# A change to a kernel

A Trainium2 kernel in raw Bass. Each change is traced through the code before it is run; then its result is given, and at the end why.

## The inputs

From the reference program:

~~~python
D_MODEL = 1024
BATCH = 1
SEQ = 512
DEPTH = 1
DEC_BATCH = 8
DEC_SEQ = 4
PAST_LEN = 2048
PAGE_SIZE = 128
SSM_WIDTH = D_MODEL // 2
SSM_GROUP = 16
SSM_GROUPS = SSM_WIDTH // SSM_GROUP
SSM_STATE = 64
NSA_HEADS = 8
HEAD_DIM = 64
NSA_WIDTH = NSA_HEADS * HEAD_DIM
NSA_KV = 2
NSA_REP = NSA_HEADS // NSA_KV
KV_WIDTH = NSA_KV * HEAD_DIM
BLK = 64
N_SEL = 16
WINDOW = 512
Q_CHUNK = 64
ROT_DIM = HEAD_DIM // 4
ROPE_THETA = 500000.0
MEM_LEN = 256
X_HEADS = 4
X_HEAD_DIM = 128
X_WIDTH = X_HEADS * X_HEAD_DIM
D_FF = 4 * D_MODEL
N_IN = SSM_WIDTH + NSA_WIDTH + 6 * KV_WIDTH + 3 * NSA_HEADS + 2 * D_MODEL
EPS = 1e-6
NEG_INF = -1e30
FORCE_SCORE = 1e4
F32 = jnp.float32
kernel_name = 'hybrid_s5_nsa_decode_step'
~~~

The reference program's inputs, by name, type and shape:

~~~text
x_prompt: float32 [1, 512, 1024]
x_sample: float32 [8, 4, 1024]
cache_nsa_kv: float32 [1, 160, 128, 4, 2, 64]
cache_win_kv: float32 [1, 8, 512, 2, 2, 64]
state_ssm: float32 [1, 8, 32, 64, 2]
cache_mem_kv: float32 [1, 8, 256, 2, 4, 128]
page_table: int32 [8, 16]
mem_prompt: float32 [1, 256, 1024]
g_mix_pre: float32 [1, 1024]
w_in: float32 [1, 1024, 3864]
ssm_lam_re: float32 [1, 32, 64]
ssm_lam_im: float32 [1, 32, 64]
ssm_log_dt: float32 [1, 32]
ssm_b_re: float32 [1, 32, 64, 16]
ssm_b_im: float32 [1, 32, 64, 16]
ssm_c_re: float32 [1, 32, 16, 64]
ssm_c_im: float32 [1, 32, 16, 64]
ssm_d: float32 [1, 512]
w_glu: float32 [1, 512, 512]
b_glu: float32 [1, 512]
cmp_pe_k: float32 [1, 64, 64]
w_cmpk1: float32 [1, 4096, 64]
w_cmpk2: float32 [1, 64, 64]
cmp_pe_v: float32 [1, 64, 64]
w_cmpv1: float32 [1, 4096, 64]
w_cmpv2: float32 [1, 64, 64]
w_br_ssm: float32 [1, 512, 1024]
w_br_nsa: float32 [1, 512, 1024]
w_out: float32 [1, 1024, 1024]
g_mix_post: float32 [1, 1024]
g_x_pre: float32 [1, 1024]
g_mem: float32 [1, 1024]
w_xq: float32 [1, 1024, 512]
w_xk: float32 [1, 1024, 512]
w_xv: float32 [1, 1024, 512]
w_xo: float32 [1, 512, 1024]
g_x_post: float32 [1, 1024]
g_mlp_pre: float32 [1, 1024]
w_up: float32 [1, 1024, 4096]
w_down: float32 [1, 4096, 1024]
g_mlp_post: float32 [1, 1024]
~~~

## The kernel

This version passes the check below. Parts that the changes do not touch are left out, as marked.

~~~python
import math
from contextlib import ExitStack
import numpy as np
import concourse.bass as bass
from concourse import mybir
F32 = mybir.dt.float32
F32R = mybir.dt.float32r
I32 = mybir.dt.int32
ALU = mybir.AluOpType
ACT = mybir.ActivationFunctionType
AX = mybir.AxisListType
P = 128
D = 1024
KD = D // P
TP, DB, DQ = 512, 8, 4
TS = DB * DQ
TOK = TP + TS
HALF = TOK // 2
NT = 5
# ... lines 20 to 27 left out
YROWS = NCH + DB
# ... lines 29 to 33 left out
MEM = 256
# ... lines 35 to 41 left out
NG2 = 2
# ... lines 43 to 50 left out
def constants():
# ... lines 52 to 82 left out
    sp = np.zeros((TS, NG2, P))
    for gg in range(NG2):
# ... lines 85 to 91 left out
def hybrid_decoder_layer(nc, A, O):
# ... lines 93 to 97 left out
    with ctx:
        sems = {}
        def sem(name):
            if name not in sems:
                sems[name] = ctx.enter_context(nc.semaphore(name))
# ... lines 103 to 108 stand in the diff
        upper = ctx.enter_context(nc.sbuf_tensor("upper", [P, ACOLS - ZS], F32))
        page_ids = ctx.enter_context(nc.sbuf_tensor("page_ids", [1, DB * PAGES], I32))
        top = [0]
        def place(cols, at=None):
            if at is None:
                at = top[0]
                top[0] += cols
            assert at + cols <= ACOLS and not at < ZS < at + cols, (at, cols)
            return upper[:, at - ZS:at - ZS + cols] if at >= ZS else arena[:, at:at + cols]
        def place_r(cols, at):
            assert at >= ZS and at + cols <= ACOLS, (at, cols)
# ... lines 120 to 123 left out
        actT = place(KD * TOK).rearrange("p (k t) -> p k t", k=KD)
        RING = 3
        ring = place(RING * 2048).rearrange("p (s c) -> p s c", s=RING)
        att0 = top[0]
# ... lines 128 to 141 left out
        R = top[0]
# ... lines 143 to 151 left out
        psum = ctx.enter_context(nc.psum_tensor("banks", [P, 8, 512], F32))
        def bank(b, cols=512, at=0, rows=P):
            return psum[0:rows, b, at:at + cols]
# ... lines 155 to 214 left out
        YT_BANK = (4, 5, 0, 1)
# ... lines 216 to 257 left out
        assert R + 9216 + 4 * PAGES * 256 <= R + 25920 and R + 26176 <= ACOLS
        HA, HB = slice(0, TP // 2), slice(TP // 2, TOK)
        NA, NB = TP // 2, TOK - TP // 2
        x = place(NT * D, att0).rearrange("p (t c) -> p t c", t=NT)
        gA = [[place(NA, att0 + m * NA) for m in range(KD)], [place(NA, R + 2048 + m * NA) for m in range(KD)]]
        gB = [[place(NB, att0 + at) for at in (2048, 2336, 2624, 3840, 4128, 4416, 4704, 2912)],
              [place(NB, at) for at in (att0 + 3200, att0 + 3488)] + [place(NB, R + 4096 + m * NB) for m in range(6)]]
        assert 3488 + NB <= 3840 and 4704 + NB <= 5 * D and KD * NA <= 2 * D
# ... lines 266 to 275 stand in the diff
        xj = place(D, ACT0 + 2048)
        gP2 = consts[:, _C["causal"][0]:_C["causal"][0] + D]
        assert _C["causal"][0] + D <= CW
# ... lines 279 to 281 left out
        gP = place(D, att0 + 5120)
        gX = place(D, att0 + 6144)
        qz = place(DB * XH * 32, att0 + 7168).rearrange("p (b h c) -> p b h c", b=DB, h=XH)
        qxT = place(XH * TOK, att0 + 8192).rearrange("p (h t) -> p h t", h=XH)
        px = place(2 * 1024, att0 + 10368).rearrange("p (s h m) -> p s h m", s=2, h=XH)
        kslots = [place(1024, at).rearrange("p (m c) -> p m c", m=2) for at in (att0 + 12416, R + 6400, R + 7424)]
        yTA = place(KD * NA, R + 2048).rearrange("p (k t) -> p k t", k=KD)
        yTB = place(KD * NB, R + 4096).rearrange("p (k t) -> p k t", k=KD)
        kv_slots = [R + 4096, R + 5120, R + 2048, R + 3072]
        kxsT = [place(1024, at).rearrange("p (h m) -> p h m", h=XH) for at in kv_slots]
        vslots = [place(1024, at).rearrange("p (m c) -> p m c", m=2) for at in kv_slots] + kslots + \
            [place(1024, att0 + 7168).rearrange("p (m c) -> p m c", m=2)]
        ss = place(512, R + 8448).rearrange("p (s m) -> p s m", s=2)
        assert att0 + 12416 + 1024 <= R and R + 8448 + 512 <= F0
        hid0 = place(32 * TOK, att0 + 5120).rearrange("p (k t) -> p k t", k=32)
        assert att0 + 5120 + 32 * TOK <= F0
# ... lines 298 to 315 left out
        chunks = []
# ... lines 317 to 365 left out
        for kind in ("xoA", "xqB"):
# ... lines 367 to 382 left out
        index = {name: i for i, (name, _) in enumerate(chunks)}
        arrived, _n = [], [0] * RING
        for i, (_, parts) in enumerate(chunks):
            _n[i % RING] += 16 * len(parts)
            arrived.append(_n[i % RING])
        BC_IN = 38 * 16
        w_sem = [sem(f"weights_{s}") for s in range(RING)]
        units = [("in", m) for m in range(15)] + [("gate", m) for m in EARLY] + [("glu", m) for m in range(4)]
        units += [("gate", m) for m in range(16) if m not in EARLY]
        unit = {name: i for i, name in enumerate(units)}
        GATES = unit[("gate", 15)] + 1
# ... lines 394 to 398 left out
        branch_at = {name: i for i, name in enumerate(branches)}
        merges = [(name[2], m) for name, m in branches if name[:2] == "bn"]
        merge_at = {name: i for i, name in enumerate(merges)}
        late = [("outA", m) for m in range(8)] + branches[BR0:] + [("xqA", m) for m in range(4)]
# ... lines 403 to 405 left out
                 ("SPV", 0), ("upA", 5), ("SPV", 1), ("upA", 6), ("upA", 7)]
        late += [("xoB", m) for m in range(8)] + [("upA", m) for m in range(8, 16)] + [("upB", m) for m in range(12, 16)]
        late += [("upB", m) for m in range(12)]
# ... lines 409 to 416 stand in the diff
            if kind[:2] == "up":
                return split_at[("upB", m // 2) if kind == "upB" and m < 12 else ("up", m // 2)]
            return split_at[(kind, m // (4 if kind[:2] == "xo" else 2))]
        last_unit = {}
        for name in late:
# ... lines 422 to 436 stand in the diff
                return (sem("late_mm"), late_at[name] + 1) if name in late_at else (sem("lin_done"), GATES + branch_at[name] + 1)
            per = 4 if kind == "glu" else 2
            return sem("lin_done"), unit[(kind, min(per * c + per - 1, 14) if kind == "in" else per * c + per - 1)] + 1
        squares = [("mem", 0), ("mem", 1)]
# ... lines 441 to 443 left out
        square_at = {name: i for i, name in enumerate(squares)}
# ... lines 445 to 449 left out
        def pair_bank(name):
            return 4 + 2 * (turns.index(name) % 2)
        up_order = [name for name in late if name[0] in ("upA", "upB")]
        projs = [name for name in late if name[0][:2] in ("ou", "xo")]
        proj_at = {name: i for i, name in enumerate(projs)}
# ... lines 455 to 476 left out
        assert PAIRS[SC_AT][0] == 0
# ... lines 478 to 482 left out
        once = {
            "tensor":
                "vecs_T lam_T h0_T c_T lags_mm lags_T z_mm hfin_T "
                "kx_T so2_T y2_sq",
# ... lines 487 to 496 stand in the diff
        step_of = {n: (f"{e}_steps_done", i + 1) for e, names in once.items() for i, n in enumerate(names.split())}
        signalled = {}
        def step(name):
            return sem(step_of[name][0]), step_of[name][1]
        def signal(ins, name, n=1):
            if name in step_of:
                s, at = step_of[name]
                assert signalled.get(s, 0) == at - 1, (name, signalled)
                signalled[s] = at
                ins.then_inc(sem(s), 1)
            else:
                ins.then_inc(sem(name), n)
# ... lines 509 to 514 left out
            def wait(self):
                self.eng.wait_ge(self.sem, self.n)
        normed = {"mix": 0, "mem": NT}
# ... lines 518 to 530 left out
        def raw_pages(eng, j, known, first, last, arrived):
            if j == 2 or j == 3:
                eng.wait_ge(*step("h_ready"))
            elif j in (0, 1, 6):
                eng.wait_ge(*freed(index[(("gate", 4), ("gate", 5), ("glu", 0))[(0, 1, 6).index(j)]]))
# ... lines 536 to 552 left out
        def sel_pages(eng, gg, kc, known):
            known.update({(gg * 4 + b, p): page for b in range(4)
                          for (_, p), page in known_pages(eng, (gg * 4 + b,), kc * 4, kc * 4 + 4).items()})
            if gg:
                eng.wait_ge(sem("page_values"), 4 * (gg - 1) + kc + 1)
# ... lines 558 to 571 left out
        def _(sp):
            nxt = [0]
            def weights(n=1):
                for _ in range(n):
                    i = nxt[0]
                    nxt[0] += 1
                    if i >= RING:
                        sp.wait_ge(*freed(i - RING))
                    for dst, src in chunks[i][1]:
                        sp.dma_start(dst, src).then_inc(w_sem[i % RING], 16)
# ... lines 582 to 618 left out
            def store_gate(m):
                sp.wait_ge(sem("lin_out"), 2 * (unit[("gate", m)] + 1))
# ... lines 621 to 656 left out
            for gg in range(NG2):
                sel_pages(sp, gg, 0, known)
                if gg == 0:
                    raw_relaid(sp, 4 * CU - 1)
                    weights(3)
                sel_pages(sp, gg, 1, known)
                if gg == 0:
                    sp.wait_ge(*step("prompt_attn_done"))
                else:
                    weights(1)
                for b in range(4):
                    w = win[gg * 4 + b].rearrange("(n p) z g d -> z p n (g d)", p=P)
                    sp.wait_ge(sem("s_mm"), gg * 20 + b + 1)
                    sp.dma_start(keys_page(b, 4), w[0]).then_inc(sem(f"k_win_{b}"), 16)
                for b in range(4):
# ... lines 672 to 678 stand in the diff
            for j in range(2):
                sp.wait_ge(sem(f"gates_out_{j}"), 16 * 3)
# ... lines 681 to 689 stand in the diff
                if b >= 3:
                    sp.wait_ge(sem("kxs_T"), b - 2)
                sp.dma_start(kslots[b % 3], A["cache_mem_kv"][0, b, :, 0].rearrange("(t p) h d -> p t (h d)", p=P))\
                    .then_inc(sem(f"k_win_{b % 3}"), 16)
            def x_again(t):
                if t < 4:
                    sp.dma_start(x[:, t, :], A["x_prompt"][0, t * P:(t + 1) * P, :]).then_inc(sem("mem_in" if t < 2 else "x2_in"), 16)
# ... lines 697 to 701 left out
            weights(index[("outB", 2)] - nxt[0])
# ... lines 703 to 707 left out
            weights(index[("up", 2)] - nxt[0])
# ... lines 709 to 730 left out
        def _(pool):
# ... lines 732 to 740 left out
            pool.wait_ge(sem("tokens_normed"), NT)
# ... lines 742 to 744 left out
            pool.wait_ge(sem("lin_out"), 2 * (unit[("in", 3)] + 1))
# ... lines 746 to 789 left out
            def inverse_rms(n):
                for _ in range(n):
# ... lines 792 to 795 left out
                    pool.tensor_scalar(var2[0:n_rows, e:e + 1], sq2[0:n_rows, e:e + 1], 1.0 / D, EPS, ALU.mult, ALU.add)\
# ... lines 797 to 799 left out
                        .then_inc(sem("inverse_rms"), 1)
            rms_n = [0]
            pool.wait_ge(*step("mhalf_set"))
            pool.wait_ge(sem("sample_pv"), 4 * NG2)
            inverse_rms(2)
            pool.wait_ge(sem("mem_out"), 8)
            mkv = mem_kv_prompt[0, 0].rearrange("(t p) z h d -> z p t (h d)", p=P)
# ... lines 807 to 812 stand in the diff
                pool.wait_ge(sem("squares"), SQ0 + 4 * m + 4)
                for j in range(2):
                    ins = pool.tensor_tensor(ysum, ysq[:, 0] if m == 0 else ysum, ysq[:, j], ALU.add) if m or j else None
# ... lines 816 to 821 left out
                                   mhalf[0:n].to_broadcast([n, c1 - c0]), ALU.pow).then_inc(sem("inverse_rms"), 1)
            pool.wait_ge(sem("mem_stored"), 32)
# ... lines 824 to 826 left out
        def _(pe):
            own = Own(pe, "pe_steps")
            mm = pe.matmul
            def done_unit(name):
                return 2 * (unit[name] + 1)
            def linear(name, lhsT, rhs, K, M=P, last_of=None):
                u = unit[name]
                if u >= 2:
                    pe.wait_ge(sem("lin_out"), 2 * (u - 1))
# ... lines 836 to 845 left out
            def chunk(name, k, n):
                i = index[name]
                pe.wait_ge(w_sem[i % RING], arrived[i])
                return slot(i, k, n)
            def prenorm_T(tag, tiles, b0=4):
                for t in tiles:
                    pe.wait_ge(sem("tokens_normed"), normed[tag] + t + 1)
                    if t >= 2:
                        pe.wait_ge(sem("xT_out"), normed[tag] + t - 1)
                    n = tile_rows(t) if tag != "mem" else P
# ... lines 856 to 865 left out
            def back(m):
                M = P
                pe.wait_ge(sem("lin_out"), done_unit(("in", m)))
# ... lines 869 to 882 left out
            def gates(ms):
                for m in ms:
                    c = chunk(("gate", m // 2), KD, 256)
                    linear(("gate", m), lambda k: c[:, k, (m % 2) * P:(m % 2) * P + P], actT, KD)
            pe.wait_ge(sem("xT_out"), 2)
# ... lines 888 to 891 left out
            pe.wait_ge(sem("xT_out"), NT)
            for m in range(2):
                signal(in_group(m, 1), "lin_done")
            for m in range(2, 15):
                c = chunk(("in", m // 2), KD, 256 if m < 14 else 24)
                if m == 14:
                    u = unit[("in", m)]
                    pe.wait_ge(sem("lin_out"), 2 * (u - 1))
# ... lines 900 to 936 left out
            for n in range(8):
                if n >= 2:
                    pe.wait_ge(sem("m1_out"), n - 1)
                if n == 4:
                    pe.wait_ge(*step("lgs_out"))
# ... lines 942 to 951 left out
            pe.wait_ge(sem("lin_out"), done_unit(("gate", 6)))
# ... lines 953 to 962 left out
            pe.wait_ge(*step("z_out"))
# ... lines 964 to 975 left out
            for q in range(4):
# ... lines 977 to 979 left out
                if q == 3:
                    pe.wait_ge(sem("lin_out"), done_unit(("gate", 10)))
# ... lines 982 to 998 left out
            pe.wait_ge(sem("lin_out"), done_unit(("gate", 11)))
# ... lines 1000 to 1034 left out
            def cmp2(u):
# ... lines 1036 to 1044 left out
                else:
# ... lines 1046 to 1049 left out
                    if first:
                        pe.wait_ge(*step("v_copied"))
# ... lines 1052 to 1054 left out
            pe.wait_ge(sem("lin_out"), done_unit(("glu", 3)))
            for i in range(NPAIR + 3):
# ... lines 1057 to 1099 left out
                if i == NPAIR:
                    pe.wait_ge(sem("cmp_out"), CU)
                    pe.wait_ge(*step("pc_ready"))
# ... lines 1103 to 1105 left out
            pe.wait_ge(*step("blocks_ready"))
# ... lines 1107 to 1112 left out
            pe.wait_ge(*step("prompt_attn_done"))
            for gg in range(NG2):
                if gg:
                    pe.wait_ge(sem("nsa_s_out"), gg)
                pe.wait_ge(*step("gtk_ready"))
                signal(mm(bank(6, 24), C("spread")[0:TS, gg * P:(gg + 1) * P], gtk[0:TS, 4, :], start=True, stop=True),
                       "gs_mm")
                pe.wait_ge(*step("qbd_ready"))
# ... lines 1121 to 1124 left out
                for u in range(5 + 1):
# ... lines 1126 to 1141 left out
                    if u >= 1:
                        n4 = gg * 5 + u - 1
                        pe.wait_ge(sem("kt_out"), 4 * n4 + 4)
                        if n4 == 0:
                            pe.wait_ge(sem("lin_out"), done_unit(("gate", 0)))
# ... lines 1147 to 1183 left out
                def pv(b, p, v, start=False, stop=False):
                    return mm(psum[b * 32:b * 32 + 32, 7, 256:384], p[:, b * 32:b * 32 + 32], v, start=start, stop=stop)
# ... lines 1186 to 1191 left out
                for i in range(PAGES):
                    for b in range(4):
                        ins = pv(b, pT_sel[:, i], kv_pg[:, KV_AT[i // 4], b, i % 4, P:256])
                        if i % 4 == 3 and b == 3:
                            signal(ins, "page_values")
# ... lines 1197 to 1201 left out
                pe.wait_ge(sem("so_out"), gg + 1)
                signal(pe.transpose(bank(7, P, 384), so_sb, ident), "so_T")
                if gg == 0:
# ... lines 1205 to 1227 stand in the diff
                if half == "B" and m in (4, 5):
                    c, k0, c0 = chunk(("bs+bn", 0), KD, 256), 4 * (kind == "bn"), (m - 4) * P
                else:
                    c, k0, c0 = chunk((kind, 2 if half == "B" and m < 4 else m // 4), 4, 512), 0, m % 4 * P
                act = ssmT if kind == "bs" else nsaT
                for k in range(4):
                    ins = mm(bank(b, N), c[:, k0 + k, c0:c0 + P], act[:, k, toks], start=(k == 0), stop=(k == 3))
                return ins
            for v in range(BR0):
                if v in (0, 2):
                    pe.wait_ge(sem("lin_out"), 2 * (GATES - 1 + v // 2))
                elif v >= 4:
                    pe.wait_ge(sem("branch_out"), v - 3)
                signal(branch(*branches[v], branch_bank(v)), "lin_done")
            pe.wait_ge(sem("mem_out"), 8)
# ... lines 1243 to 1261 left out
            def linear3(name, n, c0, K, toks, N, *freed_by):
                b = late_bank(name, *freed_by)
                pe.wait_ge(sem("w_lo"), n + 1)
                hi, lo = w_hi[:, n % 2], w_lo[:, n % 2]
                hi, lo = (w.rearrange("p (k c) -> p k c", k=K)[:, :, c0:c0 + P] for w in (hi, lo))
# ... lines 1267 to 1273 left out
            def out_unit(half, m):
                toks, N = half_of(half)
                if m == 0:
                    pe.wait_ge(sem("a_ready"), 8 if half == "A" else 16)
                linear3(("out" + half, m), split_of("out" + half, m), m % 2 * P, KD, toks, N, sem("proj_out"),
                        proj_at["out" + half, m] + 1)
            def xo_unit(half, m):
                toks, N = half_of(half)
                if m == 0:
                    pe.wait_ge(sem("oT_lo"), 2 if half == "A" else 8)
                linear3(("xo" + half, m), split_of("xo" + half, m), m % 4 * P, 4, toks, N, sem("proj_out"),
                        proj_at["xo" + half, m] + 1)
            def xq_unit(half, m):
                toks, N = half_of(half)
                if m == 0:
                    pe.wait_ge(sem("c_lo"), 2 if half == "A" else 5)
                linear3(("xq" + half, m), split_of("xq" + half, m), m % 2 * P, KD, toks, N, sem("q_out"), m + 1 + 4 * (half == "B"))
# ... lines 1291 to 1310 left out
            def keys_T(b):
                pe.wait_ge(sem(f"k_win_{b % 3}"), 16 * NG2 + 16 * (b // 3 + 1))
# ... lines 1313 to 1317 left out
            def sample_scores(s_):
                b0 = late_bank(("SS", s_), sem("ss_out"), s_ + 1)
                pe.wait_ge(*step("qz_ready"))
# ... lines 1321 to 1329 left out
                b0 = pair(("S", t), sem("px_exp"), 4 * i + 4)
# ... lines 1331 to 1350 left out
            def up_unit(half, m):
                toks, N = half_of(half)
# ... lines 1353 to 1355 left out
                linear3(("up" + half, m), split_of("up" + half, m), m % 2 * P, KD, toks, N, sem("up_out"), i + 1)
# ... lines 1357 to 1443 left out
            pe.wait_ge(*step("spT_out"))
# ... lines 1445 to 1473 left out
            for t in range(STEPS):
# ... lines 1475 to 1478 left out
                if t % 4 == 0:
                    pe.wait_ge(sem("w_lo"), n + 1)
                pe.wait_ge(sem("h_lo"), t + 1)
                hi, lo = (w[:, n % 2].rearrange("p (k c) -> p k c", k=KD) for w in (w_hi, w_lo))
# ... lines 1483 to 1513 left out
        def _(act):
# ... lines 1515 to 1526 left out
            def take(name, f, M=P):
                u = unit[name]
                act.wait_ge(sem("lin_done"), u + 1)
                for h in range(2):
                    signal(f(h, bank(2 * (u % 2) + h, (NA, NB)[h], rows=M), (HA, HB)[h]), "lin_out")
            def by_chunk(m):
                u = unit[("in", m)]
                act.wait_ge(sem("lin_done"), u + 1)
                lo, hi = bank(2 * (u % 2), NA), bank(2 * (u % 2) + 1, NB)
# ... lines 1536 to 1584 left out
            for n in range(8):
# ... lines 1586 to 1589 left out
                ps = bank(YT_BANK[n % 4], 4 * YROWS).rearrange("p (i n) -> p i n", i=4)
# ... lines 1591 to 1614 left out
            for i in range(NPAIR + 2):
# ... lines 1616 to 1635 left out
                if i == SC_AT + 2:
                    act.wait_ge(*step("pc_shifted"))
# ... lines 1638 to 1640 left out
            act.wait_ge(*step("prompt_attn_done"))
            act.wait_ge(sem("kv_stored"), 64)
            nsa_gate(0)
            for gg in range(NG2):
                act.wait_ge(sem("pcs_max"), gg + 1)
                signal(fn(pcs, bank(7, 32), ACT.Exp, bias=sst[:, 0:1], accum_out=sst[:, 1:2]), "pcs_exp")
                for u in range(20):
# ... lines 1648 to 1650 left out
                    signal(fn(keys_page(b, kc), bank(KT_BANKS[b]).rearrange("p (n k) -> p n k", n=4), ACT.Copy), "kt_out")
# ... lines 1652 to 1654 left out
                if gg == 0:
                    act.wait_ge(*step("qbd_ready"))
# ... lines 1657 to 1659 left out
            def square(kind, t, src, junk_, *wait):
                e = squares_n[0]
                squares_n[0] += 1
                assert squares[e] == (kind, t)
                n = tile_rows(t) if kind != "mem" else P
                act.wait_ge(*wait)
# ... lines 1666 to 1683 stand in the diff
                act.wait_ge(sem("merged"), e + 1)
# ... lines 1685 to 1694 stand in the diff
                act.wait_ge(sem("late_mm"), late_at[name] + 1)
                signal(fn((yTA if half == "A" else yTB)[:, m, :], bank(late_at[name] % 2, N), ACT.Copy), "proj_out")
            def q_take(half, m):
                toks, N = half_of(half)
                v = late_at[("xq" + half, m)]
                act.wait_ge(sem("late_mm"), v + 1)
                signal(fn(qxT[:, m, toks], bank(v % 2, N), ACT.Copy, scale=XD ** -0.5), "q_out")
            def y_square(i, t):
                q = NT * i + TILES.index(t)
                n = tile_rows(t)
                b0 = pair_bank((f"y{i}", t))
                square(f"y{i}", t, psum[0:n, b0:b0 + 2, :].rearrange("p b c -> p (b c)"), xj, sem("post_T"), q + 1)
            def x_square(i, t):
                square(f"x{i}", t, x[0:tile_rows(t), t, :], xj, sem("x_new"), NT * i + TILES.index(t) + 1)
            def pre_hi(i, t):
                n = tile_rows(t)
                act.wait_ge(sem("pre_T"), NT * i + TILES.index(t) + 1)
                signal(fn(A_hi[:, :, tok0(t):tok0(t) + n],
                          psum[:, 2:4, :].rearrange("p b (k t) -> p (b k) t", k=4)[:, :, 0:n], ACT.Copy), "c_hi")
            def keys_take(b):
# ... lines 1715 to 1718 left out
                signal(fn(kxsT[b % 4].rearrange("p h m -> p (h m)"), psum[:, b0:b0 + 2, :].rearrange("p b c -> p (b c)"),
                          ACT.Copy), "kxsT_out")
            def scores_take(s_):
                v = late_at[("SS", s_)]
                act.wait_ge(sem("late_mm"), v + 1)
                signal(fn(ss[:, s_, :], bank(v % 2, 256), ACT.Copy), "ss_out")
# ... lines 1725 to 1732 left out
            def heads_hi(t):
                v = late_at[("OT", t)]
                act.wait_ge(sem("late_mm"), v + 1)
                signal(fn(A_hi[:, 0:XH, tok0(t):tok0(t) + P], bank(v % 2).rearrange("p (h t) -> p h t", h=XH), ACT.Copy), "oT_hi")
            def up_take(half, m):
                toks, N = half_of(half)
                v = late_at[("up" + half, m)]
                act.wait_ge(sem("late_mm"), v + 1)
                signal(fn(hid(m)[:, toks], bank(v % 2, N), ACT.Relu), "up_out")
# ... lines 1742 to 1748 stand in the diff
            merged_hi("B", 0)
            x_square(0, 1)
            split_hi(split_at["xqA", 0])
# ... lines 1752 to 1756 left out
            split_hi(split_at["xqA", 1])
# ... lines 1758 to 1760 left out
            split_hi(split_at["outB", 0])
# ... lines 1762 to 1764 left out
            split_hi(split_at["outB", 1])
# ... lines 1766 to 1768 left out
            split_hi(split_at["outB", 2])
# ... lines 1770 to 1827 left out
            act.wait_ge(*step("sp_max"))
# ... lines 1829 to 1881 left out
            for t in range(STEPS + 2):
                if t < STEPS:
                    if t < 16:
                        act.wait_ge(sem("hid_ready"), up_order.index(("upB", 2 * t + 1)) + 1)
# ... lines 1886 to 1900 left out
        def _(dve):
            own = Own(dve, "dve_steps")
            tt, ts, stt, cp = dve.tensor_tensor, dve.tensor_scalar, dve.scalar_tensor_tensor, dve.tensor_copy
# ... lines 1904 to 1922 left out
            def prenorm(tag, src, ntiles, dst, j0, tmp, b0=4, before=None):
                def out(t):
                    n = P if tag == "mem" else tile_rows(t)
                    dve.wait_ge(sem("tokens_T"), normed[tag] + t + 1)
                    g = gain[tag]
                    ins = None
                    for h in range(2):
                        ps = bank(b0 + 2 * (t % 2) + h, 4 * P).rearrange("p (k t) -> p k t", k=4)[:, :, 0:n]
# ... lines 1931 to 1940 left out
                    n = P if tag == "mem" else tile_rows(t)
# ... lines 1942 to 1955 left out
            def setup():
                lre, lim = lr(0), lr(1)
                dve.wait_ge(*step("dt_ready"))
# ... lines 1959 to 1989 left out
                dve.wait_ge(*step("sines"))
# ... lines 1991 to 2113 left out
            for m in range(4, 15):
                dve.wait_ge(sem("back_T"), m - 3)
                M = 24 if m == 14 else P
# ... lines 2117 to 2156 left out
            dve.wait_ge(*step("z_out"))
# ... lines 2158 to 2211 left out
            for m in range(4):
                dve.wait_ge(sem("lin_out"), 2 * (unit[("glu", m)] + 1))
# ... lines 2214 to 2236 left out
            dve.wait_ge(*step("gtk_ready"))
# ... lines 2238 to 2242 left out
            def block_scores(i):
# ... lines 2244 to 2248 left out
                if i == SC_AT + 3:
                    dve.wait_ge(*step("pc_exp"))
# ... lines 2251 to 2326 left out
            for gg in range(NG2):
# ... lines 2328 to 2351 left out
                for u, kc in enumerate(KC_ORDER):
                    dve.wait_ge(sem("s_mm"), gg * 20 + u * 4 + 4)
                    ps = bank(2 + (gg * 5 + u) % 2)
# ... lines 2355 to 2361 left out
                dve.wait_ge(sem("snew_mm"), gg + 1)
# ... lines 2363 to 2379 left out
                for n in range(6):
                    dve.wait_ge(sem("ps_T"), gg * 6 + n + 1)
                    b_ = 4 + (gg * 6 + n) % 2
                    if n < 4:
                        signal(cp(pT_sel[:, n * 4:n * 4 + 4, :].rearrange("p n q -> p (n q)"), bank(b_)), "ps_out")
                    elif n == 4:
                        own(cp(pT_sel[0:TS, 16, :], bank(b_, P, 0, rows=TS)))
                        signal(cp(pT_win[0:TS, 4, :], bank(b_, P, P, rows=TS)), "ps_out")
                    else:
                        signal(cp(pT_win[:, 0:4, :].rearrange("p n q -> p (n q)"), bank(b_)), "ps_out")
                dve.wait_ge(sem("sample_pv"), 4 * (gg + 1))
                signal(cp(so_sb, bank(7, P, 256)), "so_out")
                dve.wait_ge(sem("so_T"), gg + 1)
                for g in range(2):
                    s = slice(g * 64, g * 64 + 64)
                    src = psum[s, 7, 384:512].rearrange("p (b g q r) -> p g r b q", b=4, g=2, q=DQ)[:, g]
                    dst = nsaT[s, :, TP + gg * 16:TP + gg * 16 + 16].rearrange("p r (b q) -> p r b q", q=DQ)
                    ins = cp(dst, src)
                    if g == 0:
                        own(ins)
                signal(ins, "nsa_s_out")
            def inverse_rms(kind, t):
                e = square_at[(kind, t)]
                dve.wait_ge(sem("inverse_rms"), e + 1)
                return rstd2[0:P if kind == "mem" else tile_rows(t), e:e + 1]
# ... lines 2405 to 2410 stand in the diff
                    ps = bank(4 + 2 * t + h).rearrange("p (k t) -> p k t", k=4)
                    ins = tt(mnT[:, 4 * h:4 * h + 4, t * P:(t + 1) * P], ps,
                             bc(gain["mem"][:, 4 * h:4 * h + 4].unsqueeze(2), [P, 4, P]), ALU.mult)
# ... lines 2414 to 2423 stand in the diff
            def merged_lo(half, m):
                e, toks = merge_at[half, m], half_of(half)[0]
                dve.wait_ge(sem("a_hi"), e + 1)
                signal(tt(A_lo[:, m, toks], (gA if half == "A" else gB)[0][m], A_hi[:, m, toks].bitcast(F32), ALU.subtract), "a_ready")
            def branch_take(name, m):
                v, N = branch_at[name, m], half_of(name[2])[1]
                if v < BR0:
                    b = branch_bank(v)
                    dve.wait_ge(sem("lin_done"), GATES + v + 1)
# ... lines 2433 to 2435 left out
                g0, g1 = (g_[m] for g_ in (gA if name[2] == "A" else gB))
                g_ = g0 if name[:2] == "bs" else g1
                signal(tt(g_, bank(b, N), g_, ALU.mult), "branch_out")
# ... lines 2439 to 2447 stand in the diff
            for name in branches[0:8]:
                branch_take(*name)
                if name[0] == "bnA" and name[1]:
                    merged_lo("A", name[1] - 1)
# ... lines 2452 to 2458 stand in the diff
                if e > 4:
                    merged_lo(*merges[e - 1])
            merged_lo("B", 7)
            def post(i, t):
# ... lines 2463 to 2465 left out
                if i == 0:
                    dve.wait_ge(*((sem("mem_in"), 64) if t < 2 else (sem("x2_in"), 48)))
                b0 = pair_bank((f"y{i}", t))
                ps = psum[0:n, b0:b0 + 2, :].rearrange("p b c -> p (b c)")
                link(stt(ps, ps, r, (gP, gP2)[i][0:n, :], ALU.mult, ALU.mult))
                signal(tt(x[0:n, t, :], x[0:n, t, :], ps, ALU.add), "x_new")
            def pre(i, t):
                n, q = tile_rows(t), NT * i + TILES.index(t)
# ... lines 2474 to 2478 left out
            def pre_lo(i, t):
                n, q = tile_rows(t), NT * i + TILES.index(t)
# ... lines 2481 to 2489 left out
            def scale_probs(t):
# ... lines 2491 to 2494 left out
                signal(tt(px[:, i % 2], px[:, i % 2], bc(c.unsqueeze(2), [P, XH, MEM]), ALU.mult), "px_scaled")
            def probs_take(t):
# ... lines 2497 to 2500 left out
                signal(cp(pT2.rearrange("p h m q -> p (h m q)"), psum[:, 2:4, :].rearrange("p b c -> p (b c)")), "pxT_out")
            def heads_lo(t, at):
                v = late_at[("OT", t)]
                dve.wait_ge(sem("oT_hi"), at)
                s = slice(tok0(t), tok0(t) + P)
# ... lines 2506 to 2512 stand in the diff
            branch_take("bsB", 3)
            branch_take("bnB", 0)
# ... lines 2515 to 2519 left out
            split_lo(split_at["xqA", 0])
# ... lines 2521 to 2532 left out
            split_lo(split_at["xqA", 1])
# ... lines 2534 to 2587 left out
            signal(dve.tensor_reduce(sst2[:, 0:2], ss, AX.X, ALU.max, negate=True), "sp_max")
# ... lines 2589 to 2653 left out
            dve.wait_ge(sem("inverse_rms"), SQ0 + 2)
# ... lines 2655 to 2679 left out
~~~

## The check

Each version is built for the chip and then run in the instruction-level simulator with its race detector on. The run must end, and the outputs must be finite and agree with the reference within bounds. A version can fail by a data race, a semaphore race, a deadlock, NaN or inf, wrong values, a read of memory that it has not written, or a refusal by the build. The simulator fills memory that was never written with NaN and refuses most reads of bytes that still belong to an earlier tile.

## Change 1, to the kernel above

~~~diff
--- before.py
+++ after.py
@@ -103,6 +103,12 @@
             return sems[name]
         ACOLS = 52900
         ZS = ACOLS - 16968
+        MN_LO, MN_HI = 18296, 33120
+        with nc.sbuf_tensor("below_lo", [P, MN_LO], F32):
+            with nc.sbuf_tensor("rounded_lo", [P, 2048], F32R) as rounded_lo:
+                with nc.sbuf_tensor("below_hi", [P, MN_HI - MN_LO - 2048], F32):
+                    with nc.sbuf_tensor("rounded_hi", [P, 2048], F32R) as rounded_hi:
+                        pass
         arena = ctx.enter_context(nc.sbuf_tensor("arena", [P, ZS], F32))
         with nc.sbuf_tensor("rounded", [P, ACOLS - ZS], F32R) as rounded:
             pass
@@ -266,10 +272,12 @@
         F0 = ZS
         A_hi, A_lo = (place_r(KD * TOK, F0 + i * KD * TOK).rearrange("p (k t) -> p k t", k=KD) for i in range(2))
         w_hi, w_lo = (place_r(2 * 2048, F0 + 2 * KD * TOK + i * 4096).rearrange("p (s c) -> p s c", s=2) for i in range(2))
-        memx = place(2 * D, F0).rearrange("p (t c) -> p t c", t=2)
-        memn = place(2 * D, F0 + 2048).rearrange("p (s c) -> p s c", s=2)
-        mnT = place(KD * MEM, F0 + 4096).rearrange("p (k t) -> p k t", k=KD)
-        kx = place(2 * 512, F0 + 6144).rearrange("p (t c) -> p t c", t=2)
+        memx = place(2 * D, att0 + 5120).rearrange("p (t c) -> p t c", t=2)
+        memn = place(2 * D, R + 6400).rearrange("p (s c) -> p s c", s=2)
+        mnT = place(KD * MEM, att0 + 5124).rearrange("p (k t) -> p k t", k=KD)
+        assert (MN_HI, MN_LO) == (R + 6404, att0 + 5124)
+        mn_hi, mn_lo = (a[:, :].rearrange("p (k t) -> p k t", k=KD) for a in (rounded_hi, rounded_lo))
+        kx = place(2 * 512, att0 + 7172).rearrange("p (t c) -> p t c", t=2)
         kxT = place(XH * MEM, R).rearrange("p (h m) -> p h m", h=XH)
         vx = place(2 * 512, R + 1024).rearrange("p (t c) -> p t c", t=2)
         nrm = place(2 * D, ACT0).rearrange("p (s c) -> p s c", s=2)
@@ -409,8 +417,8 @@
         for c in range(8, 16):
             late += [("up" + h, 2 * c + i) for h in "AB" for i in range(2)]
         late_at = {name: i for i, name in enumerate(late)}
-        unsplit = ("in", "gate", "glu", "xk", "xv", "bs", "bn", "bs+bn")
-        split_chunks = [i for i, (name, _) in enumerate(chunks) if name[0] not in unsplit]
+        unsplit = ("in", "gate", "glu", "bs", "bn", "bs+bn")
+        split_chunks = [i for i, (name, _) in enumerate(chunks) if name[0] not in unsplit or name == ("gate", 7)]
         split_at = {chunks[i][0]: n for n, i in enumerate(split_chunks)}
         DN0 = split_at[("down", 0)]
         def split_of(kind, m):
@@ -422,15 +430,18 @@
             if name[0][:2] in ("ou", "xq", "xo", "up"):
                 last_unit[split_of(*name)] = name
         def split_freed(n):
+            kind, c = chunks[split_chunks[n]][0]
+            if kind in ("xk", "xv"):
+                return sem("mem_mm"), 2 * (c + 1) + (4 if kind == "xv" else 0)
+            if kind == "gate":
+                return sem("lin_done"), unit["gate", 15] + 1
             if n < DN0:
                 return sem("late_mm"), late_at[last_unit[n]] + 1
             return sem("down_mm"), 4 * (n - DN0 + 1)
         def freed(i):
             kind, c = chunks[i][0]
-            if kind not in unsplit:
+            if (kind, c) in split_at:
                 return sem("w_lo"), split_at[(kind, c)] + 1
-            if kind in ("xk", "xv"):
-                return sem("mem_mm"), 2 * (c + 1) + (4 if kind == "xv" else 0)
             if kind in ("bs", "bn", "bs+bn"):
                 name = {("bs", 0): ("bsA", 3), ("bn", 0): ("bnA", 3), ("bs", 1): ("bsB", 7), ("bn", 1): ("bnB", 7),
                         ("bs", 2): ("bsB", 3), ("bn", 2): ("bnB", 3), ("bs+bn", 0): ("bnB", 5)}[kind, c]
@@ -487,10 +498,10 @@
             "vector":
                 "quarters_ready gains_ready half_angles lam_ready lam_out h0_out c_out bp_ready lags_ready roped "
                 "q_roped h_ready hfin_ready ssm_states k_rows ssm_read v_rows "
-                "pc_shifted pc_ready v_copied blocks_ready prompt_attn_done qbd_ready qz_ready sp_max "
+                "pc_shifted pc_ready v_copied blocks_ready prompt_attn_done qbd_ready mn_lo act_lo qz_ready sp_max "
                 "sp_ready y2_var",
             "scalar":
-                "dt_ready sines lgs_out gtk_ready z_out pc_exp spT_out",
+                "dt_ready sines lgs_out gtk_ready z_out pc_exp mn_hi act_hi spT_out",
             "gpsimd":
                 "x_zeroed ones_set mhalf_set eps_set kc_zeroed zrow_set UM_padded w1a_zeroed w1b_zeroed qbd_zeroed qz_zeroed",
         }
@@ -672,7 +683,7 @@
                     w = win[gg * 4 + b].rearrange("(n p) z g d -> z p n (g d)", p=P)
                     sp.dma_start(v_win[:, b], w[1]).then_inc(sem("v_win_in"), 16)
             weights(1)
-            sp.wait_ge(sem("page_values"), 4 * (NG2 - 1) + 1)
+            sp.wait_ge(sem("snew_mm"), NG2)
             for t in range(2):
                 sp.dma_start(memx[:, t, :], A["mem_prompt"][0, t * P:(t + 1) * P, :]).then_inc(sem("mem_in"), 16)
             sp.wait_ge(sem("nsa_s_out"), NG2)
@@ -681,9 +692,10 @@
             for m in EARLY:
                 for g_, toks in ((gA, HA), (gB, HB)):
                     sp.dma_start(g_[m // 8][m % 8], gate_dram[(m - 6) * P:(m - 5) * P, toks]).then_inc(sem("gates_in"), 16)
+            weights(index[("outA", 0)] - nxt[0])
+            sp.wait_ge(sem("mem_mm"), 8)
             sp.dma_start(gP[:, :], A["g_mix_post"][0].partition_broadcast(P)).then_inc(sem("gP_in"), 16)
             sp.dma_start(gX[:, :], A["g_x_pre"][0].partition_broadcast(P)).then_inc(sem("gX_in"), 16)
-            weights(index[("outA", 0)] - nxt[0])
             sp.dma_start(gP2, A["g_x_post"][0].partition_broadcast(P)).then_inc(sem("gP_in"), 16)
             weights(index[("bs", 2)] - nxt[0])
             def keys(b):
@@ -807,6 +819,7 @@
             for z, tile in enumerate((kx, vx)):
                 pool.dma_start(mkv[z], tile).then_inc(sem("mem_stored"), 16)
             pool.wait_ge(sem("merged"), 8)
+            pool.wait_ge(sem("mem_stored"), 32)
             signal(pool.memset(qz, 0.0), "qz_zeroed")
             inverse_rms(20)
             for m in range(3):
@@ -1205,23 +1218,40 @@
                     gates(range(2, 5))
                     pe.wait_ge(sem("lin_out"), done_unit(("gate", 4)))
             pe.wait_ge(sem("nsa_s_out"), 2)
-            gates((12, 13))
+            gates((12,))
             prenorm_T("mem", range(2))
-            pe.wait_ge(sem("xT_out"), normed["mem"] + 2)
+            gates((13,))
+            def split_pair(name):
+                n = split_at[name]
+                pe.wait_ge(sem("w_lo"), n + 1)
+                return (w[:, n % 2].rearrange("p (k c) -> p k c", k=KD) for w in (w_hi, w_lo))
+            pe.wait_ge(*step("mn_lo"))
             for i in range(8):
                 kind, c, t = ("xk", "xv")[i // 4], i // 2 % 2, i % 2
-                w = chunk((kind, c), KD, 256)
+                hi, lo = split_pair((kind, c))
                 if i >= 2:
                     pe.wait_ge(sem("mem_out"), i - 1)
                 for k in range(KD):
-                    ins = mm(bank(4 + i % 2, 256), mnT[:, k, t * P:(t + 1) * P], w[:, k, :], start=(k == 0), stop=(k == KD - 1))
+                    for z, (a, w) in enumerate(((mn_hi, hi), (mn_hi, lo), (mn_lo, hi))):
+                        ins = mm(bank(4 + i % 2, 256), a[:, k, t * P:(t + 1) * P], w[:, k, :],
+                                 start=(k == 0 and z == 0), stop=(k == KD - 1 and z == 2))
                 signal(ins, "mem_mm")
             pe.wait_ge(sem("mem_out"), 8)
             for h in range(XH):
                 for t in range(2):
                     ins = pe.transpose(bank(6 + h // 2, P, (h % 2) * 256 + t * P), kx[:, t, h * P:(h + 1) * P], ident)
             signal(ins, "kx_T")
-            gates((14, 15))
+            pe.wait_ge(*step("act_lo"))
+            for m in (14, 15):
+                u = unit["gate", m]
+                pe.wait_ge(sem("lin_out"), 2 * (u - 1))
+                hi, lo = split_pair(("gate", 7))
+                for h, toks in enumerate((HA, HB)):
+                    for k in range(KD):
+                        for z, (w, a) in enumerate(((hi, A_hi), (hi, A_lo), (lo, A_hi))):
+                            ins = mm(bank(2 * (u % 2) + h, (NA, NB)[h]), w[:, k, m % 2 * P:m % 2 * P + P], a[:, k, toks],
+                                     start=(k == 0 and z == 0), stop=(k == KD - 1 and z == 2))
+                signal(ins, "lin_done")
             def branch(name, m, b):
                 kind, half = name[:2], name[2]
                 toks, N = half_of(half)
@@ -1666,18 +1696,29 @@
                 if kind != "mem":
                     act.wait_ge(sem("squares"), e)
                 signal(fn(junk_[0:n], src, ACT.Square, accum_out=sq2[0:n, e:e + 1]), "squares")
-            for m in range(12, 16):
-                if m == 12:
-                    for t in range(2):
-                        square("mem", t, memx[:, t, :], memn[:, t, :], sem("mem_in"), 32)
-                    act.wait_ge(sem("nsa_s_out"), 2)
-                take(("gate", m), lambda h, ps, s: fn((gA, gB)[h][1][m % 8], ps, ACT.Sigmoid))
             def split_hi(n):
                 i = split_chunks[n]
                 act.wait_ge(w_sem[i % RING], arrived[i])
                 if n >= 2:
                     act.wait_ge(*split_freed(n - 2))
                 signal(fn(w_hi[:, n % 2], ring[:, i % RING, :], ACT.Copy), "w_hi")
+            act.wait_ge(sem("ps_T"), 6 * NG2)
+            for t in range(2):
+                square("mem", t, memx[:, t, :], memn[:, t, :], sem("mem_in"), 32)
+            act.wait_ge(sem("nsa_s_out"), 2)
+            def last_gate(m):
+                take(("gate", m), lambda h, ps, s: fn((gA, gB)[h][1][m % 8], ps, ACT.Sigmoid))
+            split_hi(split_at["xk", 0])
+            split_hi(split_at["xk", 1])
+            last_gate(12)
+            act.wait_ge(sem("xT_out"), normed["mem"] + 2)
+            signal(fn(mn_hi.rearrange("p k t -> p (k t)"), mnT.rearrange("p k t -> p (k t)"), ACT.Copy), "mn_hi")
+            last_gate(13)
+            signal(fn(A_hi.rearrange("p k t -> p (k t)"), actT.rearrange("p k t -> p (k t)"), ACT.Copy), "act_hi")
+            for name in (("xv", 0), ("xv", 1), ("gate", 7)):
+                split_hi(split_at[name])
+            for m in (14, 15):
+                last_gate(m)
             act.wait_ge(sem("mem_stored"), 32)
             def merged_hi(half, m):
                 e, toks = merge_at[half, m], half_of(half)[0]
@@ -1685,10 +1726,10 @@
                 signal(fn(A_hi[:, m, toks], (gA if half == "A" else gB)[0][m], ACT.Copy), "a_hi")
             for m in range(4):
                 merged_hi("A", m)
-            split_hi(0)
+            split_hi(split_at["outA", 0])
             for half, m in merges[4:10]:
                 merged_hi(half, m)
-            split_hi(1)
+            split_hi(split_at["outA", 1])
             def y_take(i, half, m):
                 name = (("outA", "outB"), ("xoA", "xoB"))[i][half == "B"], m
                 toks, N = half_of(half)
@@ -1742,7 +1783,7 @@
             for m in range(8):
                 y_take(0, "A", m)
                 if m in (1, 3):
-                    split_hi(2 + m // 2)
+                    split_hi(split_at["outA", 2 + m // 2])
             y_square(0, 0)
             y_square(0, 1)
             x_square(0, 0)
@@ -2405,6 +2446,18 @@
             for t in range(2):
                 r = inverse_rms("mem", t)
                 signal(ts(memn[:, t, :], memx[:, t, :], r, None, ALU.mult), "tokens_normed")
+            def split_lo(n):
+                dve.wait_ge(sem("w_hi"), n + 1)
+                signal(tt(w_lo[:, n % 2], ring[:, split_chunks[n] % RING, :], w_hi[:, n % 2].bitcast(F32), ALU.subtract), "w_lo")
+            def act_lo(n):
+                s = slice(2 * n, 2 * n + 2)
+                return tt(A_lo[:, s, :], actT[:, s, :], A_hi[:, s, :].bitcast(F32), ALU.subtract)
+            def mem_take(i):
+                kind, c, t = i // 4, i // 2 % 2, i % 2
+                dve.wait_ge(sem("mem_mm"), i + 1)
+                signal(cp((kx, vx)[kind][:, t, c * 256:(c + 1) * 256], bank(4 + i % 2, 256)), "mem_out")
+            split_lo(split_at["xk", 0])
+            dve.wait_ge(sem("tokens_normed"), normed["mem"] + 2)
             for t in range(2):
                 dve.wait_ge(sem("tokens_T"), normed["mem"] + t + 1)
                 for h in range(2):
@@ -2414,10 +2467,27 @@
                     if h == 0:
                         own(ins)
                 signal(ins, "xT_out")
-            for i in range(8):
-                kind, c, t = i // 4, i // 2 % 2, i % 2
-                dve.wait_ge(sem("mem_mm"), i + 1)
-                signal(cp((kx, vx)[kind][:, t, c * 256:(c + 1) * 256], bank(4 + i % 2, 256)), "mem_out")
+            split_lo(split_at["xk", 1])
+            dve.wait_ge(*step("mn_hi"))
+            signal(tt(mn_lo.rearrange("p k t -> p (k t)"), mnT.rearrange("p k t -> p (k t)"),
+                      mn_hi.rearrange("p k t -> p (k t)").bitcast(F32), ALU.subtract), "mn_lo")
+            mem_take(0)
+            dve.wait_ge(*step("act_hi"))
+            own(act_lo(0))
+            mem_take(1)
+            split_lo(split_at["xv", 0])
+            mem_take(2)
+            own(act_lo(1))
+            mem_take(3)
+            split_lo(split_at["xv", 1])
+            mem_take(4)
+            own(act_lo(2))
+            mem_take(5)
+            split_lo(split_at["gate", 7])
+            mem_take(6)
+            own.wait()
+            signal(act_lo(3), "act_lo")
+            mem_take(7)
             dve.wait_ge(*step("kx_T"))
             for b in range(2):
                 signal(cp(kxT[:, 2 * b:2 * b + 2, :].rearrange("p h m -> p (h m)"), bank(6 + b)), "kxT_out")
@@ -2439,9 +2509,6 @@
                 if name[:2] == "bn":
                     dve.wait_ge(sem("branch_out"), v + 1)
                     signal(tt(g0, g0, g1, ALU.add), "merged")
-            def split_lo(n):
-                dve.wait_ge(sem("w_hi"), n + 1)
-                signal(tt(w_lo[:, n % 2], ring[:, split_chunks[n] % RING, :], w_hi[:, n % 2].bitcast(F32), ALU.subtract), "w_lo")
             dve.wait_ge(sem("mem_stored"), 32)
             dve.wait_ge(sem("gates_in"), 16 * 12)
             dve.wait_ge(sem("lin_out"), 2 * GATES)
@@ -2452,7 +2519,7 @@
             merged_lo("A", 3)
             for name in branches[8:14]:
                 branch_take(*name)
-            split_lo(0)
+            split_lo(split_at["outA", 0])
             for name in branches[14:BR0]:
                 branch_take(*name)
                 e = merge_at[name[0][2], name[1]]
@@ -2506,7 +2573,7 @@
                 signal(tt(A_lo[:, 0:XH, s], bank(v % 2).rearrange("p (h t) -> p h t", h=XH), A_hi[:, 0:XH, s].bitcast(F32),
                           ALU.subtract), "oT_lo")
             for n in range(1, 4):
-                split_lo(n)
+                split_lo(split_at["outA", n])
             for m in range(3):
                 branch_take("bsB", m)
             post(0, 0)
~~~

### Trace

1. Hunks, in order.
- Allocation: `rounded_lo` (columns 18296..20344) and `rounded_hi` (33120..35168) are opened as F32R and closed before `arena`.
- Placement: `memx` att0+5120, `memn` R+6400, `mnT` att0+5124, `kx` att0+7172; views `mn_hi`, `mn_lo`.
- `unsplit`/`split_chunks`: xk, xv and gate 7 join the split chunks. `split_freed` and `freed` follow.
- Steps: `mn_lo act_lo` on vector, `mn_hi act_hi` on scalar.
- SP: memx waits `snew_mm`; gP/gX move behind the weights and `mem_mm` 8.
- Pool: `mem_stored` 32 before the `qz` memset.
- PE: gate 12, mem transposes, gate 13, three-product mem matmuls (banks 4, 5), split gates 14/15 (banks 0..3).
- ACT: new order of squares, splits, rounding and gates; literal split numbers replaced.
- DVE: `split_lo` moved up, `act_lo` pieces, interleaved `mem_take`; literals replaced.

2. Do the F32R views lie on the arena columns intended? The assert gives att0 = 13172 and R = 26716. Then R+9216 = 35932 = ZS = F0. 18296+2048+12776 = 33120, and 33120+2048 = 35168 < ZS. Byte starts 73184, 81376 and 132480 are multiples of 32. The closed-then-reused allocation is the form `rounded`/`upper` already uses, and its peak stays below the arena size. `mn_lo` covers exactly `mnT` (att0+5124..7172); `mn_hi` is R+6404..8452.

3. Overlays among the new buffers.
- `mnT` over `memx` (att0+5120..7168): DVE reads memx in the `tokens_normed` ops, and `dve.wait_ge(sem("tokens_normed"), normed["mem"] + 2)` precedes the mnT writes. ACT's squares precede `inverse_rms`, which DVE awaited.
- `mn_hi` over `memn`: ACT waits `xT_out` mem+2, which follows `tokens_T`, so the transposes have read memn.
- `mn_lo` is written in place elementwise over mnT with identical shape and step. Its input mnT comes from the same engine, and the Trainium skill (VectorE page) warns that such a read-after-write needs a wait. The wait on `mn_hi` supplies it: ACT signalled that after waiting for the last `xT_out`.

4. Later owners of those bytes.
- gP/gX (att0+5120..7168) now follow `sp.wait_ge(sem("mem_mm"), 8)`, after the last read of mn_lo.
- `kslots` 1 and 2 (R+6400..8448) are loaded by SP later in program order, behind the same wait.
- `qz` (att0+7168..8192) overlaps `kx`. Pool waits its own stores with `mem_stored` 32; `merged` 8 follows DVE's `kx_T` wait, covering the transposes.
- `qxT` starts at att0+8192, four columns inside kx's end at 8196. Its ACT writes come after `mem_stored` 32 and late matmuls, themselves behind `kx_T` on PE. Closed.

5. Earlier owners. memx is now loaded after `snew_mm` 2; memn is junk-written by ACT after `ps_T` 12. The sample-phase placements for att0+5120..8196 and R+6400..8448 are in left-out lines, as are the positions of `ssmT` and `nsaT`. These cannot be settled. The waits chosen are distinct: score matmuls for one, probability transposes for the other. `kx` and `mnT` are written only after `nsa_s_out` 2. This stays a residual doubt.

6. Does the F0 region conflict? Pages occupy F0..F0+16384, while w_hi starts at F0+8704. ACT waits `nsa_s_out` 2 before `split_hi(xk,0)`. That follows `so_out` and `sample_pv`, so PE has finished with pages and windows. A_hi is written later still. Closed.

7. Split numbering, with chunk order taken from consumption since the list is partly hidden: xk0=0, xk1=1, xv0=2, xv1=3, gate7=4, outA0=5. Slots go by n%2 on all engines. `split_hi(2)` waits `mem_mm` 2, `(3)` waits 4, `(4)` waits 6, `(5)` waits 8, `(6)` waits `lin_done` for gate 15. Each is the last use of that slot. DVE's `range(1, 4)` becomes outA 1..3 and ACT's `2 + m//2` gives outA 2 and 3. `DN0` shifts with the map. No printed literal remains stale.

8. Does the handshake run through? PE: gate 12, transposes, gate 13, wait `mn_lo`. ACT: xk0, xk1, take 12, mn_hi, take 13, act_hi. DVE: lo xk0, mnT, lo xk1, mn_lo. None waits on a later item.
- Start: take(0) needs mem_mm 1, requiring w_lo 1 and mn_lo, both earlier. `act_hi` needs gate 13, which PE issued before the mem matmuls.
- Middle: `split_lo(xv,0)` needs w_hi 3, hence mem_mm 2 and the xv0 load. That load's slot was gate 6's, freed by `lin_done` of gate 13. PE's i=4 then needs w_lo 3 and mem_out 3, both before DVE's later waits. xv1 needs mem_mm 4; its ring slot is freed by w_lo 1.
- End: gate7 split needs mem_mm 6, signalled before DVE reaches it; its load needs w_lo 2. mem_mm 8 needs w_lo 4 and mem_out 7, both produced. DVE's `act_lo(3)` needs no PE result beyond those.
- PE then waits mem_out 8, act_lo and w_lo 5. Gate 14 waits `lin_out` for gate 12, gate 15 for gate 13. All are met.

9. Does moving gP behind `weights(index[("outA", 0)] - nxt[0])` form a cycle? Those chunks need w_lo and gate and branch `lin_done`. Printed branches and their `merged` products use gA/gB, in part loaded earlier through `gates_in`, and no gP. gP is first used in `post`. No cycle.

10. Reads and writes around gates 14/15. ACT copies all 8x544 of actT after an `xT_out` value later than its writer. DVE's four pieces cover k 0..7; `own.wait()` precedes the last, so `act_lo` implies all pieces. Merged values overwrite A_hi/A_lo only after DVE's `lin_out` 2*GATES wait, thus after gate 15. xj/nrm writes also come after it.

11. PSUM and operands. mem_mm i reuses bank 4+i%2 after `mem_out` i-1; the transposes' banks 4..7 were read before mn_lo. Gate 13 uses banks in 0..3 while DVE reads 4..7. Each mem group has one start (k=0,z=0) and one stop (k=7,z=2). Both operands are F32R, written by rounding ACT copies or DVE subtracts, as linear3's are. hi·hi+hi·lo+lo·hi omits only lo·lo, a small term. Weight columns m%2*128 match gate 7's pair.

12. Step order: scalar mn_hi, act_hi, then spT_out; vector mn_lo, act_lo, then qz_ready. The printed emission agrees, so the `signalled` assert holds. Ring reuse awaits w_lo, hence both readers, so w_sem values are not overtaken.

13. No printed line yields a fault. The riskiest accesses are the early memx load and memn junk write, over hidden sample buffers; their printed guards are `sp.wait_ge(sem("snew_mm"), NG2)` and `act.wait_ge(sem("ps_T"), 6 * NG2)`. Among the visible overlays, gP over mn_lo is riskiest, closed by `sp.wait_ge(sem("mem_mm"), 8)`. The forecast is a pass, with a race over hidden placements as the main alternative.

Verdict before the run: it passes the check (chance of passing: 72 in 100).

### Result

The version passed the check. It also gave the right result on a Trainium2 chip.

## Why change 1 passed

A near version failed with a data race:

~~~text
RaceCondition: Single-core race (core 0)
WRITE(arena) without proper synchronization with prior op READ(arena) which is DVE instruction #789, but this WRITE is only synchronized with DVE instructions through #788.
Prior Instruction I-16060 : DVE TensorScalarPtr wait:S[inverse_rms]>=2 out=[dt.float32@arena_set+34140:[[35932, 128], [1, 1024]]] in=[dt.float32@arena_set+19316:[[35932, 128], [1, 1024]], dt.float32@arena_set+2585:[[35932, 128], [1, 1]]] op0=AluOpType.mult reverse0=False op1=AluOpType.bypass reverse1=False apply_transpose=False is_tensor_scalar_addr=False is_scalar_tensor_tensor=False is_tensor_tensor_scan=False negate_second_output=False  update:S[tokens_normed]++1
[cut]
~~~

From that version to this one:

~~~diff
--- before.py
+++ after.py
@@ -104,5 +104,5 @@
         ACOLS = 52900
         ZS = ACOLS - 16968
-        MN_LO, MN_HI = 18292, 33116
+        MN_LO, MN_HI = 18296, 33120
         with nc.sbuf_tensor("below_lo", [P, MN_LO], F32):
             with nc.sbuf_tensor("rounded_lo", [P, 2048], F32R) as rounded_lo:
@@ -275,8 +275,8 @@
         memx = place(2 * D, att0 + 5120).rearrange("p (t c) -> p t c", t=2)
         memn = place(2 * D, R + 6400).rearrange("p (s c) -> p s c", s=2)
-        mnT = place(KD * MEM, att0 + 5120).rearrange("p (k t) -> p k t", k=KD)
-        assert (MN_HI, MN_LO) == (R + 6400, att0 + 5120)
+        mnT = place(KD * MEM, att0 + 5124).rearrange("p (k t) -> p k t", k=KD)
+        assert (MN_HI, MN_LO) == (R + 6404, att0 + 5124)
         mn_hi, mn_lo = (a[:, :].rearrange("p (k t) -> p k t", k=KD) for a in (rounded_hi, rounded_lo))
-        kx = place(2 * 512, att0 + 7168).rearrange("p (t c) -> p t c", t=2)
+        kx = place(2 * 512, att0 + 7172).rearrange("p (t c) -> p t c", t=2)
         kxT = place(XH * MEM, R).rearrange("p (h m) -> p h m", h=XH)
         vx = place(2 * 512, R + 1024).rearrange("p (t c) -> p t c", t=2)
@@ -2458,4 +2458,5 @@
                 signal(cp((kx, vx)[kind][:, t, c * 256:(c + 1) * 256], bank(4 + i % 2, 256)), "mem_out")
             split_lo(split_at["xk", 0])
+            dve.wait_ge(sem("tokens_normed"), normed["mem"] + 2)
             for t in range(2):
                 dve.wait_ge(sem("tokens_T"), normed["mem"] + t + 1)
~~~

The tightest overlay is `mnT` on `memx`. With att0 = 13172, `memx` fills columns 18292 to 20340 and `mnT` 18296 to 20344, and DVE both reads the one and writes the other. The `h == 1` write for t = 0 already enters `memx[:, 1, :]`, which starts at 19316. `tokens_T` for t = 0 comes back through PE, which had waited only for the first `tokens_normed`, so it covers the first multiply and not the second. `dve.wait_ge(sem("tokens_normed"), normed["mem"] + 2)` covers both.

The near version lacks that line. Its message names the prior read as DVE #789, the multiply with input at `arena_set+19316`, and says that the write was synchronized only through #788. The cut message does not name the writer; likely it is that t = 0, `h == 1` `mnT` write. The rule behind the message: a later DVE instruction's write needs a wait or an explicit drain that orders it after an earlier DVE instruction's read of the same bytes. Before the change `memx` at F0 and `mnT` at F0 + 4096 were disjoint, which protected them. The four-column shift leaves this overlap in place, so it does not cure the race; its effect alone was not run.

The trace in hindsight. The forecast was right. Step 3 decided it: it quoted the `tokens_normed` wait as closing `mnT` over `memx`, the very pair of the near version's race. One number is false, in step 8: "mem_mm 8 needs w_lo 4 and mem_out 7". The i = 7 group waits `mem_out` i - 1 = 6; the handshake still closes. Steps 5, 7 and 8 leaned on left-out lines for the sample-phase placements, the chunk order and the ring slot of gate 6. The pass settles step 5's doubt for the checker, and the chip run gave the right result. Step 13 called gP over `mn_lo` the riskiest visible overlay, though the near run failed at the one that step 3 had closed.

To carry over. When a change lays an engine's output buffer over its own earlier input, check that a semaphore wait or an explicit drain before the first overlapping write covers the last read of that input, since a round trip through another engine may prove only an earlier instruction done.
